# A change to a kernel

A Trainium2 kernel in raw Bass. Each change is traced through the code before it is run; then its result is given, and at the end why.

## The inputs

From the reference program:

~~~python
D_MODEL = 1024
BATCH = 1
SEQ = 512
DEPTH = 2
N_MIXERS = 2
EPS = 1e-6
NEG_INF = -1e30
HG_HEADS = 8
HG_DK = 128
HG_DV = D_MODEL // HG_HEADS
HG_CHUNK = 64
NSA_HEADS = 16
NSA_KV = 4
NSA_GROUP = NSA_HEADS // NSA_KV
NSA_HD = D_MODEL // NSA_HEADS
CMP_LEN = 32
CMP_STRIDE = 16
SEL_LEN = 64
SEL_TOPK = 16
WINDOW = 512
Q_BLOCK = 32
FORCED_SCORE = 1e4
D_FF = 2816
CONV_W = 3
DEPTH_2 = 1
FFN_RES_WEIGHT = 0.5
CONV_DIM = D_MODEL
CONV_K = 3
GLA_HEADS = 4
GLA_DK = D_MODEL // 2 // GLA_HEADS
GLA_DV = D_MODEL // GLA_HEADS
GLA_QK = GLA_HEADS * GLA_DK
GLA_V = GLA_HEADS * GLA_DV
GATE_RANK = 16
GATE_TAU = 16.0
CHUNK = 64
IN_SIZES = (CONV_DIM, CONV_DIM, CONV_DIM, GLA_QK, GLA_QK, GLA_V, GATE_RANK, GLA_V, D_MODEL, D_MODEL)
IN_COLS = sum(IN_SIZES)
SPLIT_POINTS = tuple(int(s) for s in np.cumsum(IN_SIZES)[:-1])
_drawn_inputs = setup_inputs
def setup_inputs(seed=0):
    out = dict(first_inputs(seed))
    for name, value in second_inputs(seed + 1).items():
        if name != "x":
            out[name + "_2"] = value
    return out
def setup_inputs(seed=0):
    import zlib
    import numpy as np
    out = dict(_drawn_inputs(seed))
    spreads = {}
    factors = {'norm_mix': 4.277,
     'norm_ffn': 4.864,
     'hg_gnorm': 8.0,
     'nsa_cmp_pe': 4.323,
     'ffn_conv_b': 7.454,
     'norm_ffn1_g_2': 5.104,
     'norm_mix_g_2': 2.9,
     'gate_b_2': 4.664,
     'gla_norm_g_2': 96.659,
     'norm_ffn2_g_2': 36.008,
     'final_norm_g_2': 20.286}
    for name, (base, spread) in spreads.items():
        noise = np.random.default_rng([zlib.crc32(name.encode()), seed]).standard_normal(out[name].shape)
        drawn = base * np.exp(spread * noise) if base else spread * noise
        out[name] = __import__('jax').numpy.asarray(drawn.astype(out[name].dtype))
    for name, factor in factors.items():
        out[name] = (out[name] * factor).astype(out[name].dtype)
    return out
~~~

## The kernel

This version passes the check below. Parts that the changes do not touch are left out, as marked.

~~~python
import numpy as np
import concourse.bass as bass
from concourse import mybir
from contextlib import ExitStack
ALU = mybir.AluOpType
ACT = mybir.ActivationFunctionType
F32 = mybir.dt.float32
F32R = mybir.dt.float32r
U32 = mybir.dt.uint32
AX = mybir.AxisListType
P = 128
T = 512
D = 1024
KT = D // P
FF = 2816
FT = FF // P
UNIT = 1024
RAW_SLOTS = 5
SPLIT_SLOTS = 4
STAGED = range(16)
ON_TENSOR = ((0, 2, 1), (0, 3, 1))
# ... lines 22 to 31 left out
HALVES = (slice(0, T // 2), slice(T // 2, T))
COLS = {}
# ... lines 34 to 44 left out
NORMS = (("norm_mix0", 0, 0, False), ("norm_ffn0", 0, 1, False), ("norm_mix1", 1, 0, False),
# ... lines 46 to 49 left out
class Mark:
    def __init__(self, sem):
        self.sem, self.count, self.points, self.settled = sem, 0, {}, False
    def up(self, *key):
        self.count += 1
        self.points[key] = self.count
        return self.sem
    def also(self, *key):
        self.points[key] = self.count
# ... lines 59 to 65 left out
    def wait_ge(self, sem, value):
        if value > self.seen.get(sem.name, 0):
            self.seen[sem.name] = value
            self.eng.wait_ge(sem, value)
# ... lines 70 to 83 left out
        self.u, self.n, self.taken, self.sums = 0, 0, 0, []
class Head:
    pass
def stream_plan():
    ada = [[("a", "ada", (l, g, kp), UNIT) for g in range(12) for kp in range(4)] for l in range(2)]
    def fm(name, tiles):
        return [("w", name, (n,), UNIT) for n in tiles]
    def mix(main, extra):
        out, e = [], 0
        for i, u in enumerate(main):
            out.append(u)
            want = (i + 1) * len(extra) // len(main)
            out += extra[e:want]
            e = want
        return out
    def tm(name, groups):
        return [("w", name, (g, kp), UNIT) for g in groups for kp in range(4)]
    def down(name):
        return [("w", name, (n, k0), min(8, FT - k0) * P) for n in range(KT) for k0 in range(0, FT, 8)]
    def up(name):
        return fm(name, [t for j in range(FT) for t in (j, FT + j)])
    heads = [u for h in range(8) for name in ("hg_f", "hg_q", "hg_g") for u in fm(name, [h])]
    values = tm("hg_v", range(2))
# ... lines 107 to 113 stand in the diff
    plan += fm("nsa_out", range(8))
    plan += up("up1") + down("down1")
    plan += up("bup1") + down("bdown1")
    plan += fm("b_conv", [8 * s + i for i in range(8) for s in (1, 2, 0)])
    for i in range(8):
        plan += fm("b_ga", [i]) + fm("b_out_conv", [i])
    plan += fm("b_glr", [0])
    plan += tm("b_v", range(2))
    for h in range(4):
        plan += fm("b_k", [h]) + fm("b_q", [h]) + fm("b_r", [2 * h, 2 * h + 1])
    plan += fm("b_gb", range(8)) + fm("b_out_gla", range(8))
    plan += fm("b_o", range(8)) + up("bup2") + down("bdown2")
    return plan
# ... lines 127 to 130 left out
NSA_STEPS = [(pair, half, 4 * (2 * (pair // 4) + half) + pair % 4) for pair in range(8) for half in range(2)]
K_CHUNKS = [(k0, min(8, FT - k0)) for k0 in range(0, FT, 8)]
def build(nc, dram):
    plan = stream_plan()
    units = [u for u, entry in enumerate(plan) if entry[0] == "w"]
    n_w = len(units)
    with ExitStack() as ctx:
# ... lines 138 to 144 left out
        filled = mark("psum_filled")
        weights_hi, weights_lo = mark("weights_hi"), mark("weights_lo")
        ada_added, mod_made = mark("ada_added"), mark("mod_made")
        constants, start_act, start_vec = mark("constants"), mark("start_act"), mark("start_vec")
        norm_act, norm_vec, norm_pool = mark("norm_act"), mark("norm_vec"), mark("norm_pool")
# ... lines 150 to 165 left out
        h_hi = perm("h_hi", [P, KT, T], F32R)
        h_lo = perm("h_lo", [P, KT, T], F32R)
# ... lines 168 to 170 left out
        w_hi = [perm(f"w_hi{i}", [P, UNIT], F32R) for i in range(SPLIT_SLOTS)]
        w_lo = [perm(f"w_lo{i}", [P, UNIT], F32R) for i in range(SPLIT_SLOTS)]
# ... lines 173 to 200 left out
        def col(name, i=0, n=1):
            a, _ = COLS[name]
# ... lines 203 to 318 left out
        def stage(name, chunks, scale, norm, weight=None):
# ... lines 320 to 334 left out
        def tensor_program(e):
            w = Queue(e)
            walk = Walk()
            G, S, O = Ring(range(4)), Ring(range(4, 7)), Ring([7])
            holder = {}
            rest, mod_ring = [None], [S]
            late_norm = [None]
            def open_bank(ring, *key):
                b = ring.next()
                before, holder[b] = holder.get(b), key
                place[key] = b
                if before in emptied:
                    w.wait_ge(*emptied[before])
                return psum[b]
            def fold(keep=0):
                while len(walk.sums) > keep:
                    l, g, a = walk.sums.pop(0)
                    begun = (l, g, 1) in ON_TENSOR
                    out = bank("mod", l, g)[:, 4:8] if begun else open_bank(mod_ring[0], "mod", l, g)
                    w.wait_ge(*ada_added(l, g, 3))
                    w.wait_ge(*constants("ones"))
                    for i in range(4):
                        m = e.matmul(out[:, i:i + 1], ada_acc[a][:, i * P:(i + 1) * P], ones[:, 0:1], start=True, stop=True)
                    m.then_inc(filled.up("mod", l, g), 1)
            def follow(to):
                while walk.n < min(to, n_w):
                    step()
            def step():
# ... lines 363 to 369 left out
                elif index[2] == 3:
                    walk.sums.append((index[0], index[1], index[1] % 2))
                walk.u += 1
            def part_of_mod(u, l, g, kp):
                out = open_bank(mod_ring[0], "mod", l, g)
                w.wait_ge(*landed(u))
                w.wait_ge(*start_act("c"))
                for i in range(4):
                    for j in range(2):
                        m = e.matmul(out[:, i:i + 1], staged[u][:, j * T + i * P:j * T + (i + 1) * P],
                                     c_act[:, 2 * kp + j:2 * kp + j + 1], start=j == 0, stop=j == 1)
                m.then_inc(filled.up("mod_part", l, g, kp), 1)
            def take(*names):
                q = walk.taken
                follow(q + (len(names) if rest[0] is not None else 4))
                for i, n in enumerate(names):
# ... lines 386 to 394 stand in the diff
                for i in range(nk):
                    k = k0 + i
                    ws = slice((w0 + i) * P, (w0 + i + 1) * P)
                    if between is not None and i == between[0]:
                        between[1]()
                    for out, q, key in zip(outs, qs, keys):
                        hi, lo = w_hi[q % SPLIT_SLOTS], w_lo[q % SPLIT_SLOTS]
                        w.wait_ge(*weights_lo(q))
                        w.wait_ge(*ready(k))
                        x_hi, x_lo = (t[:, tokens] for t in src(k))
                        e.matmul(out[:, tokens], hi[:, ws], x_hi, start=first and i == 0, stop=False)
                        e.matmul(out[:, tokens], hi[:, ws], x_lo, start=False, stop=False)
                        m = e.matmul(out[:, tokens], lo[:, ws], x_hi, start=False, stop=last and i == nk - 1)
                        if i == nk - 1:
                            m.then_inc(filled.up(*key), 1)
                            filled.also("unit", q)
# ... lines 411 to 421 left out
            def means(norm, half):
                if NORMS[norm][3]:
                    mean_of_squares(norm, half, 1)
                mean_of_squares(norm, half, 0)
            def h_made(norm, half):
                return lambda k: norm_vec("h", norm, k, half)
            def products(norm, names, src=None, ready=None, folds=True):
                qs = take(*((n, (i,)) for n, i in names))
# ... lines 430 to 443 stand in the diff
                        late_norm[0] = None
                        between = (4, lambda: means(norm, 2))
                    multiply(outs, qs, FULL, rows(h_hi, h_lo), h_made(norm, 1), 0, KT, True, True, names, between)
# ... lines 447 to 452 stand in the diff
                    q, = take((name, (group, kp)))
                    hi, lo = w_hi[q % SPLIT_SLOTS], w_lo[q % SPLIT_SLOTS]
# ... lines 455 to 464 stand in the diff
                            w.wait_ge(*norm_vec("h", norm, k, 0 if tok < 2 else 1))
                            e.matmul(outs[tok], h_hi[:, k, c], hi[:, ws], start=k == 0, stop=False)
                            e.matmul(outs[tok], h_hi[:, k, c], lo[:, ws], start=False, stop=False)
                            m = e.matmul(outs[tok], h_lo[:, k, c], hi[:, ws], start=False, stop=k == KT - 1)
                        if kp == 3 or tok == 3:
                            m.then_inc(filled.up(name, group, tok) if kp == 3 else filled.up("part", q), 1)
                    filled.also("unit", q)
                    filled.also("h_read", norm)
                    fold()
            def add_to_x(s, src, ready, begin=0):
                n_chunks = len(s.chunks)
                end = s.chunks[-1][0] + s.chunks[-1][1]
                def unit(n, *chunks):
# ... lines 478 to 490 left out
                outs = [open_bank(G, s.name, n, half) for half in range(2)]
                for k0, nk in s.chunks[:-2]:
                    q, = unit(n, (k0, nk))
                    for half in range(2):
                        multiply([outs[half]], [q], HALVES[half], src, ready, k0, nk, k0 == 0, False, [("part", q)])
                    fold()
                late = s.chunks[-2:]
                qs = unit(n, *late)
                for half in range(2):
                    for i, ((k0, nk), q) in enumerate(zip(late, qs)):
                        whole = i == len(late) - 1
                        between = (4, lambda: means(s.norm, 0)) if half == 1 and i == 0 else None
                        multiply([outs[half]], [q], HALVES[half], src, ready, k0, nk, k0 == 0, whole,
                                 [(s.name, n, half) if whole else ("part", q)], between)
                rest[0] = s.norm
                if s.norm == LAST_NORM:
# ... lines 507 to 513 stand in the diff
                step()
                if walk.u in (4, 8):
                    fold()
                if walk.u == 6:
                    out = open_bank(S, "mean", 0, 2, 0)
                    w.wait_ge(*constants("ones"))
                    for k in range(KT):
# ... lines 521 to 523 left out
            fold()
            for g in range(2):
                token_products(0, "hg_v", g)
            HG, HS = Ring(range(3)), S
# ... lines 528 to 535 left out
            def hg_scores(h):
# ... lines 537 to 541 left out
                for i, half in reversed(list(enumerate(HG_SQUARES))):
                    for c in range(4):
                        for a in range(0, P, 2 * half):
                            keys = slice(c * P + a, c * P + a + half)
# ... lines 546 to 588 left out
            qs = take(*(("hg_out", (n,)) for n in range(4)))
            outs = []
            def out_part(n, k0, nk):
# ... lines 592 to 594 left out
                multiply([outs[n]], [qs[n]], FULL, rows(on_hi, on_lo), lambda k: hg_vec("split", k), k0, nk, k0 == 0, last,
                         [("hg_out", n) if last else ("part", qs[n], k0)], w0=k0)
            hg_scores(7)
            out_part(0, 0, 6)
            fold()
            mod_ring[0] = S
# ... lines 601 to 604 left out
            out_part(2, 0, 6)
            hg_mean_of_squares(7)
            out_part(3, 0, 5)
            for n in range(3):
                out_part(n, 6, 1)
            for n in range(3):
                out_part(n, 7, 1)
# ... lines 612 to 618 stand in the diff
            w.wait_ge(*weights_lo(q))
            for k in range(KT):
                ws = slice(48 * k, 48 * k + 48)
                e.matmul(out, hi[:, ws], h_hi[:, k, :], start=k == 0, stop=False)
                e.matmul(out, hi[:, ws], h_lo[:, k, :], start=False, stop=False)
                m = e.matmul(out, lo[:, ws], h_hi[:, k, :], start=False, stop=k == KT - 1)
            m.then_inc(filled.up("nsa_gate", 0), 1)
            filled.also("unit", q)
            products(2, [("nsa_kv", 0)])
            out = open_bank(S, "gate_t")
            w.wait_ge(*nsa_act("gate_rows"))
            for tok in range(4):
                m = e.transpose(out[:, 48 * tok:48 * tok + 48], pc_t[0:48, tok * P:(tok + 1) * P], ident[0:48, 0:48])
# ... lines 632 to 675 left out
            def scores(t, group):
                pair, br = t // 2, t % 2
                outs = [open_bank(S4, "s", t, half, group) for half in range(2)]
# ... lines 679 to 681 left out
                w.wait_ge(*nsa_act("keys", 4 + 2 * br + pair // 4))
# ... lines 683 to 694 left out
                for half in range(2):
                    last[half].then_inc(filled.up("s", t, half, group), 1)
# ... lines 697 to 737 left out
            qs, outs = [], []
# ... lines 739 to 780 left out
            values(15)
            for n in range(3):
                no_part(n, 6, 1)
            no_part(3, 0, 5)
            for n in range(3):
                no_part(n, 7, 1)
            no_part(3, 5, 3)
# ... lines 788 to 796 stand in the diff
                products(5, [("b_out_conv", i)], rows(c_hi, c_lo), lambda k: conv_vec("c", k))
            products(5, [("b_glr", 0)])
            token_products(5, "b_v", 0)
            for h in range(4):
                out = open_bank(S, "gla_decay", h)
                w.wait_ge(*gla_act("glr"))
                w.wait_ge(gup_landed, 16)
                e.matmul(out, gup[:, h * P:(h + 1) * P], glr[:, :], start=True, stop=True).then_inc(filled.up("gla_decay", h), 1)
            token_products(5, "b_v", 1)
            GU, GO = Ring(range(3)), Ring([7, 3])
            def gla_product(name, i):
                q, = take((name, (i,)))
                out = open_bank(GU, name, i)
                multiply([out], [q], FULL, rows(h_hi, h_lo), h_made(5, 1), 0, KT, True, True, [(name, i)])
                filled.also("h_read", 5)
# ... lines 812 to 816 left out
            def gla_scores(h):
# ... lines 818 to 822 left out
                for c in range(4):
                    keys, queries = slice(c * P, c * P + 64), slice(c * P + 64, (c + 1) * P)
# ... lines 825 to 832 left out
            def gla_states(h):
                outs = [open_bank(S, "gla_states", h, i) for i in range(2)]
# ... lines 835 to 882 left out
        def scalar_program(e):
            w = Queue(e)
            walk = Walk()
            rest, late_norm = [None], [None]
            def step():
                kind, name, index, n = plan[walk.u]
                if kind == "w":
                    q, source = walk.n, raw_of(walk.u)
                    w.wait_ge(*landed(walk.u))
                    if q >= SPLIT_SLOTS:
                        w.wait_ge(*filled("unit", q - SPLIT_SLOTS))
                    e.activation(w_hi[q % SPLIT_SLOTS][:, 0:n], source[:, 0:n], ACT.Copy).then_inc(weights_hi.up(q), 1)
                    walk.n += 1
                walk.u += 1
            def split_to(to):
                while walk.n < min(to, n_w):
                    step()
            def take(n=1):
                split_to(walk.taken + (n if rest[0] is not None else 4))
                walk.taken += n
            def square(norm, k, half, tokens, weight=None):
                which = 0 if weight is None else 1
                slot = square_places(norm, which)[0][k % 2]
                w.wait_ge(*norm_vec("x", norm, k, half))
                if k >= 2:
                    w.wait_ge(*norm_pool("sum", norm, which, k - 2))
                elif norm > 0:
                    w.wait_ge(*filled("h_read", norm - 1))
# ... lines 911 to 915 left out
            def inverse_rms(norm, half):
                tokens = FULL if half == 2 else HALVES[half]
                wd = tokens.stop - tokens.start
                two = NORMS[norm][3]
# ... lines 920 to 923 left out
                if norm > 0:
                    w.wait_ge(*filled("h_read", norm - 1))
# ... lines 926 to 928 left out
                e.activation(out, out, ACT.Exp, scale=-0.5).then_inc(norm_act.up("rstd1" if two else "rstd", norm, half), 1)
                if two:
                    r = second[:, tokens]
                    w.wait_ge(*norm_vec("var", norm, half))
# ... lines 933 to 935 left out
            def norm_tiles(norm, tiles, half, during=(), limit=SPLIT_SLOTS):
                tokens = FULL if half == 2 else HALVES[half]
                name, layer, which, two = NORMS[norm]
                for k in tiles:
                    v, hi = hl32[:, k, tokens], h_hi[:, k, tokens]
                    w.wait_ge(*norm_vec("value", norm, k, half))
                    if layer is None:
                        e.activation(hi, v, ACT.Copy).then_inc(norm_act.up("hi", norm, k, half), 1)
                    else:
                        e.activation(hi, v, ACT.Identity,
                                     bias=mod[:, layer, 24 * which + k:24 * which + k + 1]).then_inc(norm_act.up("hi", norm, k, half), 1)
                    if k in during:
# ... lines 948 to 956 stand in the diff
                w.wait_ge(*norm_vec("value", norm, k))
                e.activation(h_hi[:, k, :], hl32[:, k, :], ACT.Copy).then_inc(norm_act.up("hi", norm, k), 1)
            def add_to_x(s):
                for n in range(KT if s.norm in LATE else KT - 1):
                    for _ in s.chunks:
                        take()
                    square(s.norm, n, 0, FULL)
                    if s.weight is not None:
# ... lines 965 to 970 left out
                for _ in s.chunks[:-2]:
                    take()
                take(len(s.chunks[-2:]))
                square(s.norm, KT - 1, 0, HALVES[0])
                inverse_rms(s.norm, 0)
                if s.norm != LAST_NORM:
                    norm_tiles(s.norm, range(ahead_of(s) + 1), 0)
                square(s.norm, KT - 1, 1, HALVES[1])
                rest[0] = s.norm
                if s.norm == LAST_NORM:
                    inverse_rms(s.norm, 1)
                else:
                    norm_tiles(s.norm, range(ahead_of(s) + 1, 6), 0)
            def ffn(f):
                up, down, conv, norm = FFNS[f]
                for j in range(FT):
# ... lines 987 to 992 stand in the diff
                        late_norm[0] = None
                        inverse_rms(norm, 2)
                    s = act_sb[j % 3][:, :]
                    w.wait_ge(*ffn_vec("scaled" if conv is None else "conv", f, j))
                    e.activation(s, s, ACT.Silu).then_inc(ffn_act.up("silu", f, j), 1)
                    w.wait_ge(*ffn_vec("product", f, j))
# ... lines 999 to 1013 left out
            for g in range(2):
                for kp in range(4):
                    take()
                for tok in range(4):
                    w.wait_ge(*filled("hg_v", g, tok))
                    e.activation(hg_v[:, tok, g * T:(g + 1) * T], bank("hg_v", g, tok), ACT.Copy).then_inc(hg_act.up("v", g, tok), 1)
# ... lines 1020 to 1036 left out
            for h in range(10):
# ... lines 1038 to 1094 left out
                    e.activation(on_hi[:, older, :], hg_g[older % 2][:, :], ACT.Copy).then_inc(hg_act.up("split", older), 1)
                if h < 8:
                    take()
                if 0 <= late < 8:
                    w.wait_ge(*filled("hg_o", late))
                    if late >= 1:
                        w.wait_ge(*filled("hg_mean", late - 1))
# ... lines 1102 to 1116 stand in the diff
            emptied["nsa_gate", 0] = nsa_act("gate_rows")
            def keys_copy(tile):
                w.wait_ge(*filled("nsa_kv", tile))
                e.activation(nsa_k[tile % 2][:, (tile - 4) // 2, :], bank("nsa_kv", tile), ACT.Copy).then_inc(nsa_act.up("keys", tile), 1)
                emptied["nsa_kv", tile] = nsa_act("keys", tile)
            for i in (0, 1, 2, 3, 4, 6):
                take()
# ... lines 1124 to 1220 left out
            for i in range(8):
# ... lines 1222 to 1225 left out
                w.wait_ge(*filled("b_conv", 8 + i))
                if i >= 3:
                    w.wait_ge(*conv_vec("y", i - 3))
                e.activation(conv_a[i % 3][:, :], bank("b_conv", 8 + i), ACT.Copy).then_inc(conv_act.up("cc", i), 1)
# ... lines 1230 to 1244 left out
            def gla_values(g):
                for kp in range(4):
                    take()
                for tok in range(4):
                    w.wait_ge(*filled("b_v", g, tok))
                    e.activation(gla_v[:, tok, g * T:(g + 1) * T], bank("b_v", g, tok), ACT.Copy).then_inc(gla_act.up("v", g, tok), 1)
# ... lines 1251 to 1370 left out
        def vector_program(e):
            w = Queue(e)
            walk = Walk()
            rest, late_norm = [None], [None]
            def fold(keep=0):
                while len(walk.sums) > keep:
                    l, g = walk.sums.pop(0)
                    w.wait_ge(*filled("mod", l, g))
                    w.wait_ge(cols_landed, 16)
                    to, sums_at = mod[:, l, 4 * g:4 * g + 4], bank("mod", l, g)[:, 0:4]
                    if (l, g, 1) in ON_TENSOR:
                        e.tensor_reduce(to, bank("mod", l, g)[:, 0:8].rearrange("p (s i) -> p i s", i=4), AX.X,
                                        ALU.add).then_inc(mod_made.up("sum", l, g), 1)
                        w.wait_ge(*mod_made("sum", l, g))
                        sums_at = to
                    e.tensor_tensor(to, sums_at, col("ada_b", 48 * l + 4 * g, 4), ALU.add).then_inc(mod_made.up(l, g), 1)
                    emptied["mod", l, g] = mod_made(l, g)
            def step():
                kind, name, index, n = plan[walk.u]
                source = raw_of(walk.u)
                if kind == "w":
# ... lines 1392 to 1394 left out
                    hi = w_hi[q % SPLIT_SLOTS][:, 0:n]
                    e.tensor_tensor(w_lo[q % SPLIT_SLOTS][:, 0:n], source[:, 0:n], hi.bitcast(F32),
                                    ALU.subtract).then_inc(weights_lo.up(q), 1)
                    weights_lo.also("raw", walk.u)
                    walk.n += 1
                else:
                    l, g, kp = index
# ... lines 1402 to 1407 left out
                    for j in quarters:
                        k = 2 * kp + j
                        ws = source[:, j * T:(j + 1) * T]
                        if k == 0:
# ... lines 1412 to 1414 left out
                            e.tensor_scalar(acc, ws, c_act[:, 0:1], None, ALU.mult).then_inc(ada_added.up(l, g, kp, "first"), 1)
                            w.wait_ge(*ada_added(l, g, kp, "first"))
                        else:
                            key = (l, g, kp) if j == 1 else (l, g, kp, "first")
                            if kp > 0 and j == 0:
                                w.wait_ge(*ada_added(l, g, kp - 2 if (l, g, kp - 1) in ON_TENSOR else kp - 1))
# ... lines 1421 to 1427 left out
            def split_to(to):
                while walk.n < min(to, n_w):
                    step()
            def take(n=1):
                split_to(walk.taken + (n if rest[0] is not None else 4))
                walk.taken += n
            def residual(s, n, half, tokens):
# ... lines 1435 to 1438 left out
                if s.norm > 1:
                    w.wait_ge(*norm_vec("x2" if NORMS[s.norm - 1][3] else "x", s.norm - 1, n, 1))
                e.scalar_tensor_tensor(out=x[:, n, tokens], in0=bank(*key)[:, tokens], scalar=s.scale(n), in1=x[:, n, tokens],
                                       op0=ALU.mult, op1=ALU.add).then_inc(norm_vec.up("x", s.norm, n, half or 0), 1)
# ... lines 1443 to 1445 left out
            def norm_gain(norm):
                name, layer, which, two = NORMS[norm]
# ... lines 1448 to 1450 left out
                e.scalar_tensor_tensor(out=gain[:, :], in0=mod[:, layer, 24 * which + 8:24 * which + 16], scalar=1.0,
                                       in1=col(name, 0, 8), op0=ALU.add, op1=ALU.mult).then_inc(norm_vec.up("gain", norm), 1)
                w.wait_ge(*norm_vec("gain", norm))
                return gain[:, :]
            def variance(norm, half):
                tokens = FULL if half == 2 else HALVES[half]
                r, r1 = (late_rstd if norm in LATE else rstd)[:, tokens], first_rstd[:, tokens]
                w.wait_ge(*norm_act("rstd1", norm, half))
                w.wait_ge(*filled("mean", norm, half, 1))
                w.wait_ge(*filled("h_read", norm - 1))
                e.tensor_tensor(r, r1, bank("mean", norm, half, 1)[:, 0:tokens.stop - tokens.start], ALU.mult).then_inc(norm_vec.up("var1", norm, half), 1)
                emptied["mean", norm, half, 1] = norm_vec("var1", norm, half)
                w.wait_ge(*norm_vec("var1", norm, half))
                e.tensor_tensor(r, r, r1, ALU.mult).then_inc(norm_vec.up("var", norm, half), 1)
            def norm_tiles(norm, tiles, half, g, during=(), limit=SPLIT_SLOTS, amid=None):
                tokens = FULL if half == 2 else HALVES[half]
                name, layer, which, two = NORMS[norm]
                def value(k):
                    w.wait_ge(*norm_act("rstd", norm, half))
                    if two:
                        e.scalar_tensor_tensor(out=x[:, k, tokens], in0=x[:, k, tokens], scalar=col("final_norm", k),
                                               in1=first_rstd[:, tokens], op0=ALU.mult,
                                               op1=ALU.mult).then_inc(norm_vec.up("x2", norm, k, half), 1)
                        w.wait_ge(*norm_vec("x2", norm, k, half))
                    elif norm > 0:
                        w.wait_ge(*norm_vec("x", norm, k, half))
                        w.wait_ge(*filled("h_read", norm - 1))
                    else:
                        w.wait_ge(x_landed[k // 4], 16)
                    e.scalar_tensor_tensor(out=hl32[:, k, tokens], in0=x[:, k, tokens], scalar=g[:, k:k + 1], in1=rstd[:, tokens],
                                           op0=ALU.mult, op1=ALU.mult).then_inc(norm_vec.up("value", norm, k, half), 1)
                value(tiles[0])
                for k in tiles:
                    v, hi, lo = hl32[:, k, tokens], h_hi[:, k, tokens].bitcast(F32), h_lo[:, k, tokens]
                    if k != tiles[-1]:
                        value(k + 1)
                    if amid is not None and k == amid[0]:
                        amid[1]()
                    w.wait_ge(*norm_act("hi", norm, k, half))
                    if layer is None:
                        e.tensor_tensor(lo, v, hi, ALU.subtract).then_inc(norm_vec.up("h", norm, k, half), 1)
                    else:
                        shift = mod[:, layer, 24 * which + k:24 * which + k + 1]
                        e.scalar_tensor_tensor(out=lo, in0=v, scalar=shift, in1=hi, op0=ALU.add,
                                               op1=ALU.subtract).then_inc(norm_vec.up("h", norm, k, half), 1)
                    if half == 2:
                        norm_vec.also("h", norm, k, 0)
                        norm_vec.also("h", norm, k, 1)
                    if k in during:
# ... lines 1500 to 1511 stand in the diff
                w.wait_ge(*filled("h_read", norm - 1))
                g = col(NORMS[norm][0], k)
                if NORMS[norm][3]:
                    e.tensor_scalar(v, x[:, k, :], col("final_norm", k), g, ALU.mult, ALU.mult).then_inc(norm_vec.up("value", norm, k), 1)
                else:
                    e.tensor_scalar(v, x[:, k, :], g, None, ALU.mult).then_inc(norm_vec.up("value", norm, k), 1)
                w.wait_ge(*norm_act("hi", norm, k))
                e.tensor_tensor(h_lo[:, k, :], v, hi, ALU.subtract).then_inc(norm_vec.up("h", norm, k, 1), 1)
            def late_factor(norm):
                if NORMS[norm][3]:
                    variance(norm, 2)
                    w.wait_ge(*norm_act("rstd", norm, 2))
                    e.tensor_tensor(late_rstd, late_rstd, first_rstd[:, :], ALU.mult).then_inc(norm_vec.up("factor", norm), 1)
                    w.wait_ge(*norm_vec("factor", norm))
                else:
                    w.wait_ge(*norm_act("rstd", norm, 2))
            def first_normed(norm, k):
                e.scalar_tensor_tensor(out=x[:, k, :], in0=x[:, k, :], scalar=col("final_norm", k), in1=first_rstd[:, :],
                                       op0=ALU.mult, op1=ALU.mult).then_inc(norm_vec.up("x2", norm, k, 1), 1)
            def add_to_x(s):
# ... lines 1532 to 1547 left out
                if s.norm == LAST_NORM:
                    residual(s, KT - 1, 1, HALVES[1])
                    for half in range(2):
                        tokens = HALVES[half]
                        w.wait_ge(*norm_act("rstd", LAST_NORM, half))
                        for k in range(KT):
                            w.wait_ge(*norm_vec("x", LAST_NORM, k, half))
                            e.scalar_tensor_tensor(out=x[:, k, tokens], in0=x[:, k, tokens], scalar=col("b_final_norm", k),
                                                   in1=rstd[:, tokens], op0=ALU.mult,
                                                   op1=ALU.mult).then_inc(norm_vec.up("out", k, half), 1)
                    return
                norm_tiles(s.norm, range(6), 0, g, amid=(ahead_of(s) - 1, lambda: residual(s, KT - 1, 1, HALVES[1])))
                rest[0] = s.norm
            def causal_conv(mk, key, done, out, source, wts, bias=None):
                if bias is None:
# ... lines 1563 to 1567 left out
                                       op1=ALU.add).then_inc(mk.up("conv1", *key), 1)
                w.wait_ge(*mk("conv1", *key))
                e.scalar_tensor_tensor(out=out[:, 2:T], in0=source[:, 0:T - 2], scalar=wts[0], in1=out[:, 2:T], op0=ALU.mult,
                                       op1=ALU.add).then_inc(mk.up(done, *key), 1)
            def ffn(f):
                up, down, conv, norm = FFNS[f]
                for j in range(FT):
# ... lines 1575 to 1580 stand in the diff
                    s = act_sb[j % 3][:, :]
                    if conv is not None:
                        wn, bn = conv
                        w.wait_ge(*filled(up, j))
                        if j >= 3:
                            w.wait_ge(*ffn_act("mid", f, j - 3))
                            w.wait_ge(*ffn_vec("mid", f, j - 3))
                        causal_conv(ffn_vec, (f, j), "conv", s, bank(up, j), [col(wn, 22 * i + j) for i in range(3)], col(bn, j))
                        emptied[up, j] = ffn_vec("conv", f, j)
                    else:
                        if late_norm[0] is not None:
# ... lines 1592 to 1605 left out
                    w.wait_ge(*filled(up, FT + j))
                    e.tensor_tensor(s, s, bank(up, FT + j), ALU.mult).then_inc(ffn_vec.up("product", f, j), 1)
# ... lines 1608 to 1625 left out
            for h in range(10):
# ... lines 1627 to 1652 left out
                if h < 8:
# ... lines 1654 to 1661 left out
                    for i, half in enumerate(HG_SQUARES):
# ... lines 1663 to 1665 left out
                        e.tensor_tensor(to[:, :, 0:half], last, spans[:, :, 0:half], ALU.subtract).then_inc(hg_vec.up("keys", h, i), 1)
# ... lines 1667 to 1743 left out
            def maxima(t, group):
                pair, br = t // 2, t % 2
                for half in range(2):
                    for i in SCORE_TILES[group]:
# ... lines 1748 to 1750 left out
                        w.wait_ge(*filled("s", t, half, group))
# ... lines 1752 to 1757 left out
            def factors(t):
                pair, br = t // 2, t % 2
                sm, first, head = sums[pair % 2], 2 * br, NSA_STEPS[2 * pair][2]
# ... lines 1761 to 1796 left out
            def result(k):
                hi, lo = no_tiles(k)
                w.wait_ge(*nsa_act("o", k))
                e.tensor_tensor(lo, bank("no", k), hi.bitcast(F32), ALU.subtract).then_inc(nsa_vec.up("o", k), 1)
# ... lines 1801 to 1825 left out
            for i in range(8):
# ... lines 1827 to 1832 left out
                w.wait_ge(*filled("b_conv", 16 + i))
                e.tensor_tensor(a, a, bank("b_conv", 16 + i), ALU.mult).then_inc(conv_vec.up("a", i), 1)
# ... lines 1835 to 1841 left out
                w.wait_ge(*filled("b_conv", i))
                e.tensor_tensor(y, y, bank("b_conv", i), ALU.mult).then_inc(conv_vec.up("gated", i), 1)
# ... lines 1844 to 1991 left out
        def gpsimd_program(e):
            w = Queue(e)
            def square_sums_of(norm):
                for k in range(KT - 1):
                    for which in range(2 if NORMS[norm][3] else 1):
# ... lines 1997 to 1999 left out
                        if k == 0:
                            if norm > 0:
                                w.wait_ge(*filled("h_read", norm - 1))
# ... lines 2003 to 2083 left out
        def sync_program(e):
            w = Queue(e)
            done = [0]
            def load_to(u1):
                for u in range(done[0], min(u1, len(plan))):
                    if u not in STAGED and ring_at(u) >= RAW_SLOTS:
                        b = u - RAW_SLOTS
                        kind, name, index, n = plan[b]
                        w.wait_ge(*(weights_lo("raw", b) if kind == "w" else ada_added(*index)))
                    e.dma_start(raw_of(u)[:, 0:plan[u][3]], src_of(u)).then_inc(landed(u)[0], 16)
# ... lines 2094 to 2106 left out
            for half in range(2):
                tokens = HALVES[half]
                for k in (3, 7):
                    w.wait_ge(*norm_vec("out", k, half))
# ... lines 2111 to 2118 left out
        def _(eng):
            tensor_program(eng)
        @block.scalar
        def _(eng):
            scalar_program(eng)
        @block.vector
        def _(eng):
            vector_program(eng)
        @block.gpsimd
        def _(eng):
            gpsimd_program(eng)
        @block.sync
        def _(eng):
# ... lines 2132 to 2141 left out
def kernel(**inputs):
# ... lines 2143 to 2164 left out
    ada = a["ada_w"].reshape(2, 4, 2, P, 12, T).transpose(0, 4, 1, 3, 2, 5)
# ... lines 2166 to 2180 left out
        "b_conv": _tiles(b_in[:, 0:3 * D]), "b_q": _tiles(b_in[:, 3072:3584]), "b_k": _tiles(b_in[:, 3584:4096]),
# ... lines 2182 to 2194 left out
~~~

## The check

Each version is built for the chip and then run in the instruction-level simulator with its race detector on. The run must end, and the outputs must be finite and agree with the reference within bounds. A version can fail by a data race, a semaphore race, a deadlock, NaN or inf, wrong values, a read of memory that it has not written, or a refusal by the build. The simulator fills memory that was never written with NaN and refuses most reads of bytes that still belong to an earlier tile.

## Change 1, to the kernel above

~~~diff
--- before.py
+++ after.py
@@ -107,7 +107,7 @@
     plan = ada[0][:16] + values[:4]
     plan += mix(values[4:], ada[0][16:22]) + mix(heads, ada[0][22:40]) + fm("hg_out", range(8))
     ffn0 = up("up0") + down("down0")
-    plan += mix(ffn0[:-8], ada[0][40:] + ada[1]) + ffn0[-8:]
+    plan += ffn0[:4] + mix(ffn0[4:-8], ada[0][40:] + ada[1]) + ffn0[-8:]
     plan += tm("nsa_v", range(1)) + [("w", "nsa_gate", (0,), 8 * 48)]
     plan += fm("nsa_kv", (0, 1, 2, 3, 4, 6)) + fm("nsa_q", [0]) + fm("nsa_kv", [5]) + fm("nsa_q", [1])
     plan += fm("nsa_kv", [7]) + fm("nsa_q", range(2, 8))
@@ -386,9 +386,6 @@
                     assert plan[units[q + i]][1:3] == n, (plan[units[q + i]], n)
                 walk.taken += len(names)
                 return list(range(q, q + len(names)))
-            def follow_ahead(n):
-                for _ in range(2):
-                    follow(min(walk.n + 1, walk.taken - n + 4))
             def rows(hi, lo):
                 return lambda k: (hi[:, k, :], lo[:, k, :])
             def multiply(outs, qs, tokens, src, ready, k0, nk, first, last, keys, between=None, w0=0):
@@ -430,14 +427,6 @@
                 outs = [open_bank(G, n, i) for n, i in names]
                 if src is not None:
                     multiply(outs, qs, FULL, src, ready, 0, KT, True, True, names)
-                elif rest[0] is not None:
-                    rest[0] = None
-                    firsts = [(*n, "half") for n in names]
-                    multiply(outs, qs, HALVES[0], rows(h_hi, h_lo), h_made(norm, 0), 0, KT, True, True, firsts,
-                             (1, lambda: means(norm, 1)))
-                    follow_ahead(len(names))
-                    multiply(outs, qs, HALVES[1], rows(h_hi, h_lo), h_made(norm, 1), 0, KT, True, True, names)
-                    filled.also("h_read", norm)
                 else:
                     between = None
                     if late_norm[0] is not None:
@@ -447,6 +436,42 @@
                     filled.also("h_read", norm)
                 if folds:
                     fold()
+            def products_by_halves(norm, names, rings):
+                qs = take(*((n, (i,)) for n, i in names))
+                rest[0] = None
+                outs = [open_bank(ring, n, i) for ring, (n, i) in zip(rings, names)]
+                for half in range(2):
+                    for a in (0, 2):
+                        keys = names[a:a + 2] if half else [(*n, "half") for n in names[a:a + 2]]
+                        between = (4, lambda: means(norm, 1)) if half == 0 and a == 0 else None
+                        multiply(outs[a:a + 2], qs[a:a + 2], HALVES[half], rows(h_hi, h_lo), h_made(norm, half), 0, KT, True, True,
+                                 keys, between)
+                filled.also("h_read", norm)
+                fold()
+            def token_products_by_halves(norm, name, group):
+                outs = [open_bank(G, name, group, tok) for tok in range(4)]
+                qs = take(*((name, (group, kp)) for kp in range(4)))
+                rest[0] = None
+                for half in range(2):
+                    for kp, q in enumerate(qs):
+                        hi, lo = w_hi[q % SPLIT_SLOTS], w_lo[q % SPLIT_SLOTS]
+                        w.wait_ge(*weights_lo(q))
+                        if half == 0 and kp == 2:
+                            means(norm, 1)
+                        for tok in (2 * half, 2 * half + 1):
+                            c = slice(tok * P, (tok + 1) * P)
+                            for j in range(2):
+                                k = 2 * kp + j
+                                ws = slice(j * T, (j + 1) * T)
+                                w.wait_ge(*norm_vec("h", norm, k, half))
+                                e.matmul(outs[tok], h_hi[:, k, c], hi[:, ws], start=k == 0, stop=False)
+                                e.matmul(outs[tok], h_hi[:, k, c], lo[:, ws], start=False, stop=False)
+                                m = e.matmul(outs[tok], h_lo[:, k, c], hi[:, ws], start=False, stop=k == KT - 1)
+                            if kp == 3 or tok == 3:
+                                m.then_inc(filled.up(name, group, tok) if kp == 3 else filled.up("part", q), 1)
+                        filled.also("unit", q)
+                filled.also("h_read", norm)
+                fold()
             def token_products(norm, name, group):
                 outs = [open_bank(G, name, group, tok) for tok in range(4)]
                 for kp in range(4):
@@ -455,10 +480,6 @@
                     w.wait_ge(*weights_lo(q))
                     for tok in range(4):
                         c = slice(tok * P, (tok + 1) * P)
-                        if kp == 0 and tok == 2 and rest[0] is not None:
-                            rest[0] = None
-                            means(norm, 1)
-                            follow_ahead(1)
                         for j in range(2):
                             k = 2 * kp + j
                             ws = slice(j * T, (j + 1) * T)
@@ -507,7 +528,11 @@
                     means(s.norm, 1)
             def ffn(f):
                 up, down, conv, norm = FFNS[f]
-                for j in range(FT):
+                begun = 0
+                if rest[0] is not None:
+                    begun = 2
+                    products_by_halves(norm, [(up, 0), (up, FT), (up, 1), (up, FT + 1)], [G, G, O, S])
+                for j in range(begun, FT):
                     products(norm, [(up, j), (up, FT + j)])
                 add_to_x(down, rows(mid_hi, mid_lo), lambda k: ffn_vec("mid", f, k))
             while walk.u < 17:
@@ -612,7 +637,7 @@
             out_part(3, 5, 3)
             add_to_x(HG_OUT, rows(on_hi, on_lo), lambda k: hg_vec("split", k), begin=4)
             ffn(0)
-            token_products(2, "nsa_v", 0)
+            token_products_by_halves(2, "nsa_v", 0)
             q, = take(("nsa_gate", (0,)))
             hi, lo = w_hi[q % SPLIT_SLOTS], w_lo[q % SPLIT_SLOTS]
             out = open_bank(G, "nsa_gate", 0)[0:48, :]
@@ -788,9 +813,8 @@
             add_to_x(NSA_OUT, no_tiles, no_made, begin=4)
             ffn(1)
             ffn(2)
-            for i in range(8):
-                products(5, [("b_conv", 8 + i)])
-                products(5, [("b_conv", 16 + i)])
+            products_by_halves(5, [("b_conv", i) for i in (8, 16, 0, 9)], [G] * 4)
+            for i in [17, 1] + [8 * s + i for i in range(2, 8) for s in (1, 2, 0)]:
                 products(5, [("b_conv", i)])
             for i in range(8):
                 products(5, [("b_ga", i)])
@@ -948,9 +972,12 @@
                         split_to(min(walk.n + 1, limit))
             def finish_norm(n):
                 norm, rest[0] = rest[0], None
+                first = walk.taken - n
                 inverse_rms(norm, 1)
+                split_to(first + 3)
                 norm_tiles(norm, range(6, KT), 0)
-                norm_tiles(norm, range(KT), 1, during=(3, 5), limit=walk.taken - n + 4)
+                split_to(first + 4)
+                norm_tiles(norm, range(KT), 1)
             def load_log_exp():
                 e.preload_act_table_set("natural_log_exp_and_others")
             def gained(norm, k):
@@ -987,6 +1014,7 @@
                     if rest[0] is not None:
                         take(2)
                         finish_norm(2)
+                        split_to(walk.taken + 4)
                     else:
                         take(2)
                     if late_norm[0] is not None:
@@ -1102,15 +1130,19 @@
                     e.activation(hg_sq[:, :], bank("hg_o", late), ACT.Square).then_inc(hg_act.up("square", late), 1)
             add_to_x(HG_OUT)
             ffn(0)
-            for kp in range(4):
-                take()
-                if rest[0] is not None:
-                    finish_norm(1)
-            for tok in range(4):
+            def token_values(tok):
                 src = bank("nsa_v", 0, tok).rearrange("p (g d) -> p g d", d=HD)
                 w.wait_ge(*filled("nsa_v", 0, tok))
                 e.activation(v_tm[:, tok, :, :], src, ACT.Copy).then_inc(nsa_act.up("v", tok), 1)
                 emptied["nsa_v", 0, tok] = nsa_act("v", tok)
+            take()
+            finish_norm(1)
+            for tok in (0, 1):
+                token_values(tok)
+            for kp in (1, 2, 3):
+                take()
+            for tok in (2, 3):
+                token_values(tok)
             take()
             w.wait_ge(*filled("nsa_gate", 0))
             e.activation(pc_t[0:48, :], bank("nsa_gate", 0)[0:48, :], ACT.Sigmoid).then_inc(nsa_act.up("gate_rows"), 1)
@@ -1500,12 +1532,12 @@
                         split_to(min(walk.n + 1, limit))
             def finish_norm(n):
                 norm, rest[0] = rest[0], None
-                two = NORMS[norm][3]
-                if two:
-                    variance(norm, 1)
                 g = col(NORMS[norm][0], 0, 8) if NORMS[norm][1] is None else gain[:, :]
+                first = walk.taken - n
+                split_to(first + 3)
                 norm_tiles(norm, range(6, KT), 0, g)
-                norm_tiles(norm, range(KT), 1, g, during=(3, 5), limit=walk.taken - n + 4)
+                split_to(first + 4)
+                norm_tiles(norm, range(KT), 1, g)
             def gained(norm, k):
                 v, hi = hl32[:, k, :], h_hi[:, k, :].bitcast(F32)
                 w.wait_ge(*norm_vec("x", norm, k, 1))
@@ -1575,6 +1607,7 @@
                     if rest[0] is not None:
                         take(2)
                         finish_norm(2)
+                        split_to(walk.taken + 4)
                     else:
                         take(2)
                     fold()
~~~

### Trace

1. The hunks, in order.
- Plan: `ffn0[:4] + mix(ffn0[4:-8], ...)` moves the ada units of block ffn0 behind its first four weight units.
- Tensor: `follow_ahead` and the `rest` branch of `products` go. `products_by_halves` and `token_products_by_halves` arrive (rings G, O, S; semaphores `filled`, `weights_lo`). `token_products` loses its `means(norm, 1)`.
- Tensor `ffn`: starts with four units in `[G, G, O, S]`, then `range(begun, FT)`. `nsa_v` and `b_conv` use the new functions.
- Scalar and vector `finish_norm`: `during` is replaced by `split_to(first + 3)` and `split_to(first + 4)`. Vector loses `variance(norm, 1)`. Both `ffn` gain `split_to(walk.taken + 4)`.
- Scalar `nsa_v`: copies go through `token_values`, with tok 0 and 1 before the last three takes.

2. Do the plan and the takes agree? `up` gives 0, FT, 1, FT+1, which is the name list in `ffn`; the loop then resumes at j = 2. `b_conv` in the plan is 8, 16, 0, 9, 17, 1, 10, 18, 2 and so on. The new code takes (8, 16, 0, 9), then 17, 1, then 10, 18, 2 up to 15, 23, 7. The assertion in `take` holds.

3. Does accumulation survive two halves in one bank? In `multiply`, half 0 finishes columns 0–255 with `stop`, then half 1 starts on columns 256–511 of the same bank. The Trainium skill's PSUM page says a first matmul clears the bank's bits, not its data. Half 0 is finished by then, so its sums stay. In `token_products_by_halves` each tok has its own bank and runs k = 0 to 7 without another start. Both are sound.

4. Are slots released too early? `filled.also("unit", q)` is recorded in half 0 and recorded again in half 1 with a later count under the same key, so the last record stands. With kp < 3 the half-1 increment is on tok 3; with kp = 3 it is on tok 2 and tok 3. Each follows the last use of that unit's weights, and matmuls complete in order on TensorE.

5. Is `variance` still needed in `finish_norm`? `late_factor` calls `variance(norm, 2)` for a norm with the fourth field set, and `first_normed` serves the same case. Membership of LATE is in left-out lines, so whether every such norm is late is not settled here.

6. How many weight units are split when each new block begins? Call its first unit q0. `take(n)` with `rest` None does `split_to(walk.taken + 4)`.
- After HG_OUT, with one unit per output tile, the last take starts at q0−1 and splits through q0+2.
- After `down0`, each n has three units (8, 8 and 6 chunks). For n = 7 the first is q0−3: `take()` splits through q0. Then `take(len(s.chunks[-2:]))` is `take(2)` from q0−2: `split_to(q0 + 2)`, so q0 and q0+1 are split and q0+2 is not.
- `norm_tiles` in `add_to_x` has no `during`, so it splits nothing more. The vector walk uses the same `take`, though its `add_to_x` lines are partly left out.

7. `ffn(0)`, norm 1. Tensor pair a = 0 uses q0 and q0+1, both split. At k = 4 it calls `means(norm, 1)`; tiles 0 to 3 of half 0 come from `add_to_x`. Scalar runs `inverse_rms(1, 1)`, then the splits, then tiles 6 and 7. Pair a = 2 needs q0+3, which `split_to(first + 4)` supplies before the half-1 tiles; slot q0−1 was released in `add_to_x`. Then `split_to(walk.taken + 4)` reaches q0+5, which needs q0 and q0+1 released by half 1 of the first pair; that needs only tiles already made. This order can proceed, provided the ring used inside `mean_of_squares` (left out) does not hand back a bank just opened.

8. `nsa_v`, norm 2, tensor side, half 0.
- kp = 0: waits `weights_lo(q0)`, k = 0 and 1, tok 0 and 1.
- kp = 1: waits `weights_lo(q0 + 1)`, k = 2 and 3.
- kp = 2: `w.wait_ge(*weights_lo(q))` with q = q0+2, and only afterwards `if half == 0 and kp == 2: means(norm, 1)`.
So the matmuls for mean (2, 1) stand behind the wait for unit q0+2. No other printed call issues `means(2, 1)`: `add_to_x` calls it with half 0, and with half 1 only for LAST_NORM.

9. Who raises `weights_lo(q0 + 2)`? Vector's subtraction reads `w_hi`, which ScalarE writes with the `weights_hi.up(q)` copy. Vector does try early, with `split_to(first + 3)` at the head of its `finish_norm`, but it depends on ScalarE's copy.

10. When does ScalarE make that copy? For `nsa_v` it runs `take()` with `rest` set: `split_to(q0 + 1)`, which does nothing. Then `finish_norm(1)`: `first = q0`, then `inverse_rms(norm, 1)`, and only then `split_to(first + 3)`. `inverse_rms` turns the half-1 mean into the inverse root; its wait and read are in left-out lines, but the mean has to come from the tensor's `means(2, 1)`. ScalarE's queue is strict FIFO, so the copy cannot overtake.

11. Could another split already cover q0+2? Step 6 counts 0 extra: the walk stands at q0+2 exactly, meaning index q0+1 is the last. `Queue.wait_ge` skips only values already seen, and this one is new. The removed code had `means(norm, 1)` under `kp == 0 and tok == 2`, needing just unit q0, so no such cycle existed. The circle is: TensorE waits for `weights_lo(q0+2)`, VectorE for `weights_hi(q0+2)`, ScalarE for mean (2, 1), and TensorE holds that mean's matmuls behind its wait.

12. `b_conv`, norm 5, also follows a three-unit down, with q0 and q0+1 split. There `means` sits inside the first pair, before any wait on q0+2, so that place has no such circle. `token_values(0)` and `(1)` precede the takes of kp 1 to 3; by then `finish_norm` has split to q0+4, enough for half 0.

13. Weighing: the circle in steps 8 to 11 does not depend on timing. It would be met at `nsa_v`, before NSA and any output. The bank question of step 7, if it were a fault, would also be a hang. Nothing earlier gives wrong data or an illegal operand in the printed lines. The forecast is a deadlock.

Verdict before the run: it deadlocks (chance of passing: 5 in 100).

### Result

The version deadlocked.

~~~text
DeadlockException: Deadlock detected!
simulate(): machine quiescent with 34 timeline(s) still parked — deadlock:
  core 0 I-14485: parked on SemWait { wait: SyncWait { sync_type: semaphore, id: 100, ant_name: Some("psum_filled"), wait_mode: sem_ge_imm, wait_value: Some(200), wait_reg: None }, receive_overhead_ns: 8 }
  core 0 I-18241: parked on SemWait { wait: SyncWait { sync_type: semaphore, id: 101, ant_name: Some("weights_hi"), wait_mode: sem_ge_imm, wait_value: Some(111), wait_reg: None }, receive_overhead_ns: 7 }
[cut]
~~~

## Trying a fix

Steps 8 to 11 found it. Before `nsa_v` the plan has 8 + 24 + 8 + 68 = 108 weight units, so VectorE's `weights_hi` 111 is q0+2 = 110. The `psum_filled` 200 wait is likely ScalarE's for mean (2, 1). The repair issues that mean before the unit wait.

~~~diff
--- before.py
+++ after.py
@@ -456,7 +456,7 @@
                     for kp, q in enumerate(qs):
                         hi, lo = w_hi[q % SPLIT_SLOTS], w_lo[q % SPLIT_SLOTS]
-                        w.wait_ge(*weights_lo(q))
                         if half == 0 and kp == 2:
                             means(norm, 1)
+                        w.wait_ge(*weights_lo(q))
                         for tok in (2 * half, 2 * half + 1):
                             c = slice(tok * P, (tok + 1) * P)
~~~

The mean then needs only units q0 and q0+1 and the half-1 squares, so ScalarE can finish `inverse_rms` and copy q0+2. Increments on TensorE keep their order. The remaining risk is a fault hidden behind `nsa_v`: the bank order of `ffn(1)` and `b_conv`, or the removed `variance` if a two-mean norm is not late. The printed order of `b_conv` can proceed, so a pass is likely. Chance of passing: 85 in 100.

The patched version passed the check.

The run confirms that the circle is gone and that neither the `ffn(1)` and `b_conv` bank order nor the missing `variance` hid a second fault in this check; the patched version was not run on a chip. The patch cures the fault. It gives up nothing: TensorE's matmuls keep their order, and only one wait moves behind the mean. That `psum_filled` 200 is ScalarE's wait stays a guess at left-out lines.

## Why change 1 failed

The deciding rule is queue order in the code, with the strict FIFO that the Trainium skill's PSUM page gives ScalarE. Before the change the half-1 mean at `nsa_v` stood where only that block's first unit had been awaited, so it could not close this circle. A chip would hang too, since the Trainium skill's page on hangs lists unsatisfiable semaphore waits as a cause; not run.

The trace in hindsight. The forecast was right, by the right cause. Steps 8 to 11 decide it.

Step 7 is false in "then the splits, then tiles 6 and 7": `split_to(first + 3)` precedes those tiles, but `split_to(first + 4)` follows them. The conclusion there is unharmed. Step 4 is false in "Each follows the last use of that unit's weights": with kp = 3 the tok 2 increment precedes tok 3's reads of the same unit. The recorded count is the one after tok 3, so the release is still sound.

Steps 5 and 7 left doubts about `variance` and the ring inside `mean_of_squares`. The patched version keeps both arrangements, so neither fails this check. The contents of `inverse_rms` and VectorE's wait on `weights_hi` rested on left-out lines; the awaited count supports the second, and the pass after moving one wait bears out the circle.

To carry over. When a change moves a statistic's matmuls relative to waits for prefetched weights, count the units already split at that point, and check that no wait ahead of the statistic needs a unit whose split stands behind that statistic on another engine's queue.
